# Two-layer trunk with pooling, memory attention and paged latent attention

A Trainium2 kernel in Tile, and a series of changes to it. Each change is traced through the code, then its result is given.

The kernel keeps activations transposed, with features on partitions and 512 sequence columns plus 32 sample columns, and splits fp32 operands into two fp32r parts so that `mm3` forms a product with three matmuls. The first layer joins gated pooling groups with memory attention. The second layer joins memory attention with latent attention, where `step` interleaves paged-cache rounds for the samples with the eight heads and `combine` merges the rounds with the newest tokens. Matmuls and transposes run on the Tensor engine, PSUM evacuation on the Scalar and Vector engines, elementwise work on these and the GpSimd engine, and loads on DMA queues. Tile orders accesses of different engines to the SBUF pools and PSUM banks and gives each tag a fixed number of slots.

## The inputs

The reference program's inputs, by name, type and shape:

~~~text
x_prompt: float32 [1, 512, 1024]
x_sample: float32 [8, 4, 1024]
state_pool: float32 [1, 8, 15, 1024]
cache_ckv: float32 [320, 128, 256]
cache_krope: float32 [320, 128, 64]
cache_mem_k: float32 [2, 8, 256, 4, 128]
cache_mem_v: float32 [2, 8, 256, 4, 128]
page_table: int32 [8, 32]
mem_prompt: float32 [1, 256, 1024]
g_norm: float32 [2, 1024]
w_in_a: float32 [1, 1024, 3072]
w_pool_grp: float32 [1, 4, 256, 256]
pool_scale: float32 [1, 1024]
w_in_b: float32 [1, 1024, 2432]
g_q_latent: float32 [1, 384]
w_q_up: float32 [1, 384, 1536]
g_kv_in: float32 [1024]
w_kv_down: float32 [1024, 320]
g_kv_latent: float32 [256]
w_k_up: float32 [256, 8, 128]
w_v_up: float32 [256, 8, 128]
g_mem: float32 [2, 1024]
w_mem_k: float32 [2, 1024, 512]
w_mem_v: float32 [2, 1024, 512]
w_out: float32 [2, 1536, 1024]
g_final: float32 [1024]
~~~

## The kernel

This version passes the check below. Parts that the changes do not touch are left out, as marked.

~~~python
from contextlib import ExitStack
import concourse.bass as bass
import concourse.tile as tile
from concourse import mybir
from concourse._compat import with_exitstack
F32 = mybir.dt.float32
F32R = mybir.dt.float32r
U32 = mybir.dt.uint32
I32 = mybir.dt.int32
AF = mybir.ActivationFunctionType
ALU = mybir.AluOpType
AX = mybir.AxisListType
P = 128
D = 1024
KD = 8
SEQ = 512
NB = 8
NT = 4
NS = NB * NT
N = SEQ + NS
HALF = N // 2
EPS = 1e-6
MEM_SCALE = 128 ** -0.5
MLA_SCALE = 192 ** -0.5
PAD = 15
ULEN = PAD + SEQ + NB * (PAD + NT)
SOFF = PAD + SEQ
C_ID, C_MASK, C_JSUM, C_SEL = 0, 128, 256, 384
C_NCOS, C_NSIN, C_IFIX, C_MOD, C_TMASK, C_ALL = 416, 448, 480, 544, 546, 550
@with_exitstack
def trunk_kernel(ctx: ExitStack, tc: tile.TileContext, A, O):
    nc = tc.nc
    PSUM = bass.MemoryType.PSUM
    count = [0]
    def nm(s):
        count[0] += 1
        return f"{s}{count[0]}"
    class Pool:
        def __init__(self, name, side, **tags):
            self.cm = tc.tile_pool(name=nm(name), bufs=1, side=side, reuse_waits="tile")
            self.p = self.cm.__enter__()
            self.tags = tags
        def __call__(self, tag, dt=F32, n=None):
            size, bufs = self.tags[tag]
            t = self.p.tile([P, size], dt, tag=tag, name=nm(tag), bufs=bufs)
            return t if n is None else t[:, :n]
        def close(self):
            self.cm.__exit__(None, None, None)
    class Banks:
        def __init__(self, **tags):
            self.cm = tc.tile_pool(name=nm("ps"), bufs=1, space=PSUM, reuse_waits="tile")
            self.p = self.cm.__enter__()
            self.tags = tags
        def __call__(self, tag):
            return self.p.tile([P, 512], F32, tag=tag, name=nm(tag), bufs=self.tags[tag])
        def close(self):
            self.cm.__exit__(None, None, None)
    def fr(ap):
        return ap.bitcast(F32)
    turn = [0]
    def evac(out, src):
        turn[0] += 1
        if turn[0] % 4:
            nc.scalar.copy(out, src)
        else:
            nc.vector.tensor_copy(out, src)
    def split(h, l, src, eng=None):
        nc.scalar.copy(h, src)
        (eng or nc.vector).tensor_tensor(out=l, in0=src, in1=fr(h), op=ALU.subtract)
        return h, l
    def mm3(out, wh, wl, xh, xl, start, stop):
        nc.tensor.matmul(out, lhsT=wh, rhs=xh, start=start, stop=False)
        nc.tensor.matmul(out, lhsT=wh, rhs=xl, start=False, stop=False)
        nc.tensor.matmul(out, lhsT=wl, rhs=xh, start=False, stop=stop)
    const_cm = tc.tile_pool(name="const", bufs=1, side="left")
    const = const_cm.__enter__()
    small = Pool("small", "left", s=(16, 24))
    pr = Pool("pr", "left", r=(N, 1))
    pt = Pool("pt", "left", t=(N, 4))
    pw = Pool("pw", "left", wr=(D, 3), wh=(D, 2), wl=(D, 2))
    ph = Pool("ph", "left", h=(N, 16))
    px = Pool("px", "left", x=(N, 8))
    ps_ = Banks(pa=4, tr=3, ac=1)
    def cst(shape, dt=F32):
        return const.tile(shape, dt, name=nm("c"))
    def st(n):
        return small("s", n=n)
    cp = cst([P, C_ALL])
    ident = cp[:, C_ID : C_ID + P]
    cmask = cp[:, C_MASK : C_MASK + P]
    jsum = cp[:, C_JSUM : C_JSUM + P]
    sel = cp[:, C_SEL : C_SEL + NS]
    ncos = cp[:, C_NCOS : C_NCOS + 32]
    nsin = cp[:, C_NSIN : C_NSIN + 32]
    ifix = cp[:, C_IFIX : C_IFIX + 64].rearrange("p (g c) -> p g c", g=4)
    ones = cst([P, 1])
    nc.gpsimd.memset(ones, 1.0)
    mhalf = cst([P, 16])
    nc.gpsimd.memset(mhalf, -0.5)
    def transpose(out, in_, k=P):
        nc.tensor.transpose(out, in_, ident[:k, :k])
    G_N, G_KV, G_M, G_PS, G_CKV, G_Q, NG = 0, 16, 24, 40, 48, 50, 53
    gT = cst([P, NG])
    nc.sync.dma_start(gT, A["gains"])
    xT = [px("x") for _ in range(KD)]
    first = [pw("wr") for _ in range(2)]
    for k in range(KD):
        nc.sync.dma_start(xT[k], A["x_T"][k])
        if k < 2:
            nc.sync.dma_start(first[k].rearrange("p (k c) -> p k c", k=KD), A["w_in_a"][20 + k])
    nc.sync.dma_start(cp, A["c_pack"])
    def gain(base, k):
        return gT[:, base + k : base + k + 1]
    def rstd_cols(ssq, n, rows, width, r=None):
        v = st(n)
        nc.vector.tensor_scalar(
            out=v[:rows], in0=ssq[:rows], scalar1=1.0 / width, scalar2=EPS, op0=ALU.mult, op1=ALU.add
        )
        r = st(n) if r is None else r
        nc.gpsimd.tensor_tensor(out=r[:rows], in0=v[:rows], in1=mhalf[:rows, :n], op=ALU.pow)
        return r
    def spread(r, bc):
        ps = ps_("tr")
        for j in range(4):
            transpose(ps[:, j * P : (j + 1) * P], r[:, j : j + 1].broadcast_to([P, P]))
        nc.vector.tensor_copy(bc[:, :SEQ], ps)
        ps = ps_("tr")
        transpose(ps[:, :NS], r[:NS, 4:5].broadcast_to([NS, P]), NS)
        nc.vector.tensor_copy(bc[:, SEQ:], ps[:, :NS])
        return bc
    def rstd_from_T(tiles, width, bc):
        acc = pt("t")
        for i, t in enumerate(tiles):
            if i == 0:
                nc.scalar.activation(acc, t, AF.Square)
            else:
                tmp = pt("t")
                nc.scalar.activation(tmp, t, AF.Square)
                nc.vector.tensor_tensor(out=acc, in0=acc, in1=tmp, op=ALU.add)
        ps = ps_("tr")
        for j in range(4):
            nc.tensor.matmul(ps[:, j : j + 1], lhsT=acc[:, j * P : (j + 1) * P], rhs=ones, start=True, stop=True)
        nc.tensor.matmul(ps[:NS, 4:5], lhsT=acc[:, SEQ:], rhs=ones, start=True, stop=True)
        s = st(5)
        nc.vector.memset(s, 1.0)
        nc.vector.tensor_copy(s[:, :4], ps[:, :4])
        nc.vector.tensor_copy(s[:NS, 4:5], ps[:NS, 4:5])
        return spread(rstd_cols(s, 5, P, width), bc)
    def normed(base, also={}, do=None):
        out = []
        for k in range(KD):
# ... lines 152 to 160 left out
    def load_w(src, k, c):
        t = pw("wr")
        v = t[:, : k * c].rearrange("p (k c) -> p k c", k=k)
        nc.sync.dma_start(v, src)
        return t, v
    def split_w(t, k, c, eng=None):
        n = k * c
        h, l = split(pw("wh", F32R, n), pw("wl", F32R, n), t[:, :n], eng)
        return h.rearrange("p (k c) -> p k c", k=k), l.rearrange("p (k c) -> p k c", k=k)
    def products(ps, half, wh, wl, c, xs, ks):
        o = half * HALF
        n = len(ks)
        for i, k in enumerate(ks):
            h, l = xs[k]
            mm3(
                ps, wh[:, i, c], wl[:, i, c], h[:, o : o + HALF], l[:, o : o + HALF], i == 0, i == n - 1
            )
    def proj(wh, wl, c0, cn, xs, ks, done):
        for half in range(2):
            ps = ps_("pa")
            products(ps[:cn, :HALF], half, wh, wl, slice(c0, c0 + cn), xs, ks)
            done(half, ps)
    def unit(w, xs, f, z, part, eng=None):
        t, v = load_w(w[f], KD, P)
        wh, wl = split_w(t, KD, P, eng or nc.gpsimd)
        proj(wh, wl, 0, P, xs, range(KD), lambda half, ps: part(z, half, ps))
        return z
    def scaled(out, half, ps, bc, scale=None, rows=P):
        o = half * HALF
        if scale is None:
# ... lines 191 to 202 left out
    def gate_part(z, half, ps):
# ... lines 204 to 214 left out
        )
    def gate_unit(w, xs, f, z, eng=None):
        return unit(w, xs, f, z, gate_part, eng)
    memr = cst([P, 2])
    def mem_project(l, kvp):
# ... lines 220 to 287 left out
        return res
    def mem_scores(ma, h, qh, ql, kv):
        kh, kl = kv[:2]
        es = []
# ... lines 292 to 306 left out
        return es
    def mem_values(ma, h, es, kv, gate):
        vh, vl = kv[2:]
        po = ps_("pa")
        for m in range(2):
            ps = ps_("tr")
            for i in range(4):
                transpose(ps[:, i * P : (i + 1) * P], es[i // 2][:, i % 2, m * P : (m + 1) * P])
            th, tl = ma("p", F32R), ma("p", F32R)
            split(th, tl, ps)
            c = slice(h * P, (h + 1) * P)
            mm3(po, vh[:, m, c], vl[:, m, c], th, tl, m == 0, m == 1)
        nc.vector.tensor_tensor(out=gate[:, :SEQ], in0=po, in1=gate[:, :SEQ], op=ALU.mult)
    def spread_view(z):
        return z.rearrange("p (h b c) -> p h b c", h=4, c=36)[:, :, :, :NT]
    def mem_sample(l, zp, qz, gates, between):
        ss = ps_("ac")
        for b in range(NB):
            t = zp("cs")
            nc.sync.dma_start(t, A["mem_kT"][l, b].rearrange("p h m -> p (h m)"))
            for h in range(4):
                nc.tensor.matmul(
                    ss[h * NS : (h + 1) * NS, :256],
                    lhsT=qz[:, h * 288 + b * NS : h * 288 + (b + 1) * NS],
                    rhs=t[:, h * 256 : (h + 1) * 256],
                    start=b == 0,
                    stop=b == NB - 1,
                )
        nx, sm, rs = st(1), st(1), st(1)
        nc.vector.tensor_reduce(out=nx, in_=ss[:, :256], axis=AX.X, op=ALU.max, negate=True)
        e = zp("e")
        nc.scalar.activation(e[:, :256], ss[:, :256], AF.Exp, bias=nx, accum_out=sm)
        nc.vector.reciprocal(out=rs, in_=sm)
        nc.vector.tensor_scalar_mul(e[:, :256], e[:, :256], rs)
        between[0]()
        ps = ps_("tr")
        for m in range(2):
            transpose(ps[:, m * P : (m + 1) * P], e[:, m * P : (m + 1) * P])
        ptz = []
        for m in range(2):
            z = zp("z")
            nc.gpsimd.memset(z, 0.0)
            nc.vector.tensor_copy(
                spread_view(z), ps[:, m * P : (m + 1) * P].rearrange("p (h b t) -> p h b t", h=4, b=NB)
            )
            ptz.append(z)
        os_ = ps_("ac")
        for b in range(NB):
            if b == 4:
                between[1]()
            t = zp("cs")
            vv = t.rearrange("p (m f) -> p m f", m=2)
            nc.sync.dma_start(vv, A["cache_mem_v"][l, b].rearrange("(m p) h c -> p m (h c)", p=P))
            for m in range(2):
                for h in range(4):
                    nc.tensor.matmul(
                        os_[h * NS : (h + 1) * NS, :P],
                        lhsT=ptz[m][:, h * 288 + b * NS : h * 288 + (b + 1) * NS],
                        rhs=vv[:, m, h * P : (h + 1) * P],
                        start=b == 0 and m == 0,
                        stop=b == NB - 1 and m == 1,
                    )
        o = zp("e")
        nc.vector.tensor_copy(o[:, :P], os_[:, :P])
        ps = ps_("tr")
        transpose(ps[:, :P], o[:, :P])
        for h in range(4):
            nc.vector.tensor_tensor(
                out=gates[h][:, SEQ:], in0=ps[:, h * NS : (h + 1) * NS], in1=gates[h][:, SEQ:], op=ALU.mult
            )
    def mem_branch(w, xs, f0, l, gates, between):
        kvp = Pool("kvp", "right", kh=(D, 1), kl=(D, 1), vh=(D, 1), vl=(D, 1))
        kv = mem_project(l, kvp)
        zp = Pool("zp", "right", z=(1152, 3), e=(512, 3), p=(512, 4), q=(512, 4), cs=(D, 4))
        qz = zp("z")
        nc.gpsimd.memset(qz, 0.0)
        def q_unit(i):
            def part(q, half, ps):
                o = half * HALF
                n = HALF if half == 0 else SEQ - HALF
                nc.vector.scalar_tensor_tensor(
                    out=q[:, o : o + n],
                    in0=ps[:, :n],
                    scalar=MEM_SCALE,
                    in1=rstd[:, o : o + n],
                    op0=ALU.mult,
                    op1=ALU.mult,
                )
                if half:
                    nc.vector.scalar_tensor_tensor(
                        out=spread_view(qz)[:, i],
                        in0=ps[:, n:HALF].rearrange("p (b t) -> p b t", b=NB),
                        scalar=MEM_SCALE,
                        in1=rstd[:, SEQ:].rearrange("p (b t) -> p b t", b=NB),
                        op0=ALU.mult,
                        op1=ALU.mult,
                    )
            q = unit(w, xs, f0 + i, zp("q"), part)
            return split(zp("q", F32R), zp("q", F32R), q)
        q = q_unit(0)
        between(0)
        for i in range(4):
            es = mem_scores(zp, i, *q, kv)
            if i < 3:
                q = q_unit(i + 1)
                mem_values(zp, i, es, kv, gates[i])
                between(i + 1)
        mem_sample(
            l, zp, qz, gates, (lambda: (between(4), mem_values(zp, 3, es, kv, gates[3])), lambda: between(5))
        )
        zp.close()
        kvp.close()
    wa = A["w_in_a"]
    pg = Pool("pg", "right", g=(N, 13))
    gm, gt = [], [None] * 8
    w0 = Pool("w0", "right", h=(D, 2), l=(D, 2))
    fw = [(w0("h", F32R), w0("l", F32R)) for _ in range(2)]
    def first_w(i, part):
        c = slice(part * 512, part * 512 + 512)
        split(fw[i][0][:, c], fw[i][1][:, c], first[i][:, c])
    hx = normed(G_N, {0: (0, 0), 1: (1, 0), 3: (0, 1), 4: (1, 1)}, first_w)
    fps = [(ps_("pa"), ps_("pa")) for _ in range(2)]
    for k in range(KD):
        for i in range(2):
            wh, wl = (t.rearrange("p (k c) -> p k c", k=KD) for t in fw[i])
            for half in range(2):
                o = half * HALF
                h, l = hx[k]
                mm3(
                    fps[i][half][:, :HALF],
                    wh[:, k, :],
                    wl[:, k, :],
                    h[:, o : o + HALF],
                    l[:, o : o + HALF],
                    k == 0,
                    k == KD - 1,
                )
    rstd = rstd_from_T(xT, D, pr("r"))
    t, v = load_w(wa[22], KD, P)
    wh, wl = split_w(t, KD, P)
    fps.append((ps_("tr"), ps_("ac")))
    for half in range(2):
        products(fps[2][half][:, :HALF], half, wh, wl, slice(0, P), hx, range(KD))
    w0.close()
    for i in range(3):
        gm.append(pg("g"))
        for half in range(2):
            gate_part(gm[i], half, fps[i][half])
    def gate_a(f):
        gt[f] = gate_unit(wa, hx, 8 + f, pg("g"))
    for i in range(3, 4):
        gm.append(gate_unit(wa, hx, 20 + i, pg("g"), nc.vector))
    mem_branch(wa, hx, 16, 0, gm, lambda i: gate_a((6, 7, 4, 5, 2, 3)[i]))
    up = Pool(
        "up", "right", sp=(KD * NB * PAD, 1), us=(PAD + NB * PAD, 2), wg=(512, 2), wh=(512, 2), wl=(512, 2),
        u=(ULEN, 3), v=(ULEN, 3), x=(N, 8),
    )
    sp = up("sp")
    nc.sync.dma_start(sp, A["state_T"])
    def pool_unit(g, i, xs):
        w = 2 << g
        def part(u, half, ps):
            if half == 0:
                nc.gpsimd.memset(u[:, :PAD], 0.0)
                nc.vector.tensor_tensor(out=u[:, PAD : PAD + HALF], in0=ps[:, :HALF], in1=rstd[:, :HALF], op=ALU.mult)
                return
            n = SEQ - HALF
            nc.vector.tensor_tensor(out=u[:, PAD + HALF : SOFF], in0=ps[:, :n], in1=rstd[:, HALF:SEQ], op=ALU.mult)
            nc.vector.tensor_tensor(
                out=u[:, SOFF:].rearrange("p (b s) -> p b s", b=NB)[:, :, PAD:],
                in0=ps[:, n:HALF].rearrange("p (b t) -> p b t", b=NB),
                in1=rstd[:, SEQ:].rearrange("p (b t) -> p b t", b=NB),
                op=ALU.mult,
            )
        f = 2 * g + i
        u = unit(wa, hx, f, up("u"), part)
        su = u[:, SOFF:].rearrange("p (b s) -> p b s", b=NB)
        c = slice(f * NB * PAD, (f + 1) * NB * PAD)
        nc.gpsimd.tensor_copy(su[:, :, :PAD], sp[:, c].rearrange("p (b s) -> p b s", b=NB))
        us = up("us")
        nc.scalar.copy(us[:, :PAD], u[:, SEQ : SEQ + PAD])
        nc.scalar.copy(us[:, PAD:].rearrange("p (b s) -> p b s", b=NB), su[:, :, NT:])
        nc.gpsimd.dma_start(O["pool_T"][f], us)
        cur = u
        for e in range(g + 1):
            d = 1 << e
            nx = up("v")
            lo = 2 * d - 1
            nc.vector.tensor_tensor(out=nx[:, lo:], in0=cur[:, lo:], in1=cur[:, lo - d : ULEN - d], op=ALU.add)
            cur = nx
        nc.vector.tensor_tensor(out=cur[:, PAD : PAD + 16], in0=cur[:, PAD : PAD + 16], in1=ifix[:, g, :], op=ALU.mult)
        p = pt("t")
        nc.vector.scalar_tensor_tensor(
            out=p[:, :SEQ], in0=cur[:, PAD:SOFF], scalar=1.0 / w, in1=u[:, PAD:SOFF], op0=ALU.mult, op1=ALU.subtract
        )
        nc.vector.scalar_tensor_tensor(
            out=p[:, SEQ:].rearrange("p (b t) -> p b t", b=NB),
            in0=cur[:, SOFF:].rearrange("p (b s) -> p b s", b=NB)[:, :, PAD:],
            scalar=1.0 / w,
            in1=su[:, :, PAD:],
            op0=ALU.mult,
            op1=ALU.subtract,
        )
        xs.append(split(up("x", F32R), up("x", F32R), p))
    def pool_mixed(g, xs):
        tg = up("wg")
        nc.sync.dma_start(
            tg.rearrange("p (k d) -> p k d", k=2), A["w_pool_grp"][0, g].rearrange("(k p) d -> p k d", p=P)
        )
        wgh, wgl = split(up("wh", F32R), up("wl", F32R), tg)
        wgh = wgh.rearrange("p (k d) -> p k d", k=2)
        wgl = wgl.rearrange("p (k d) -> p k d", k=2)
        for i in range(2):
            f = 2 * g + i
            def done(half, ps):
                o = half * HALF
                nc.vector.scalar_tensor_tensor(
                    out=gt[f][:, o : o + HALF],
                    in0=ps[:, :HALF],
                    scalar=gain(G_PS, f),
                    in1=gt[f][:, o : o + HALF],
                    op0=ALU.mult,
                    op1=ALU.mult,
                )
            proj(wgh, wgl, i * P, P, xs, range(2), done)
    pooled = {g: [] for g in range(4)}
    for g, f in ((3, None), (2, None), (1, 0), (0, 1)):
        pool_unit(g, 0, pooled[g])
        pool_unit(g, 1, pooled[g])
        if g < 3:
            pool_mixed(g + 1, pooled[g + 1])
        if f is not None:
            gate_a(f)
    pool_mixed(0, pooled[0])
    up.close()
    gh = Pool("gh", "right", h=(N, 12))
    order = [8, 9, 10, 11, 6, 7, 4, 5, 2, 3, 0, 1]
    mixed = {}
    for k in order:
        mixed[k] = split(gh("h", F32R), pg("g", F32R), gm[k - 8] if k >= 8 else gt[k])
    wo = A["w_out_a"]
    for f in range(KD):
        pts = [ps_("pa"), ps_("pa")]
        for s in range(2):
            t = pw("wr")
            nc.sync.dma_start(t[:, :768], wo[f, s].rearrange("p k c -> p (k c)"))
            wh, wl = split_w(t, 6, P, nc.gpsimd)
            for half in range(2):
                o = half * HALF
# ... lines 556 to 587 left out
    dram = ctx.enter_context(tc.tile_pool(name="dram", bufs=1, space=bass.MemoryType.DRAM))
    x1d = dram.tile([4, P, D], F32, name="x1d")
# ... lines 590 to 617 left out
    def rope_T(x, rows, n, tab, tmp):
        cosT, sinT = tab
        sw, y = tmp(), tmp()
        for r in range(0, rows, 64):
            nc.scalar.copy(sw[r : r + 32, :n], x[r + 32 : r + 64, :n])
            nc.vector.tensor_copy(sw[r + 32 : r + 64, :n], x[r : r + 32, :n])
        nc.vector.tensor_tensor(out=sw[:rows, :n], in0=sw[:rows, :n], in1=sinT[:rows, :n], op=ALU.mult)
        nc.vector.tensor_tensor(out=y[:rows, :n], in0=x[:rows, :n], in1=cosT[:rows, :n], op=ALU.mult)
        nc.vector.tensor_tensor(out=y[:rows, :n], in0=y[:rows, :n], in1=sw[:rows, :n], op=ALU.add)
        return y
# ... lines 628 to 642 left out
    for f in range(2):
        nc.vector.tensor_copy(ckT_s[:, f, :], ck[f][:, SEQ:])
    nc.vector.tensor_copy(krT_s, kr[:64, SEQ:])
    ckx = [split(pc("c", F32R), pc("c", F32R), ck[f][:, :SEQ]) for f in range(2)]
    kkh, kkl = pc("c", F32R), pc("c", F32R)
    for r in (0, 64):
        nc.scalar.copy(kkh[r : r + 64, :SEQ], kr[:64, :SEQ])
    for r in (0, 64):
        nc.vector.tensor_tensor(out=kkl[r : r + 64, :SEQ], in0=kr[:64, :SEQ], in1=fr(kkh)[:64, :SEQ], op=ALU.subtract)
    rp.close()
    wb = A["w_in_b"]
    cq = []
    for f in range(3):
        cq.append(unit(wb, hx, f, cr("c"), lambda z, half, ps: scaled(z, half, ps, rstd)))
    rq = rstd_from_T(cq, 384, pc("r"))
    cqs = cst([P, 3, NS])
    cqx = []
    for k in range(3):
        nc.vector.tensor_scalar_mul(cq[k], cq[k], gain(G_Q, k))
        nc.vector.tensor_copy(cqs[:, k, :], cq[k][:, SEQ:])
        cqx.append(split(pc("c", F32R), pc("c", F32R), cq[k][:, :SEQ]))
    cr.close()
    pg = Pool("pg", "right", g=(N, 9))
    pm = Pool("pm", "right", g=(N, 4))
    QT = cst([P, 2, NB, NS])
    Qr = [cst([P, NB, NS]) for i in range(2)]
    for i in range(2):
        nc.gpsimd.memset(Qr[i], 0.0)
    def sample_q():
        sq = Pool("sq", "left", a=(512, 4), w=(2048, 1), wq=(1536, 2))
        ps = ps_("ac")
        for k in range(3):
            t = sq("wq")
            nc.sync.dma_start(t.rearrange("p (f c) -> p f c", f=12), A["w_q"][:, :, k, :])
            for j in range(4):
                nc.tensor.matmul(
                    ps[j * NS : (j + 1) * NS, :384],
# ... lines 680 to 706 left out
        nc.vector.tensor_tensor(out=t2, in0=x2, in1=cb, op=ALU.mult)
        nc.vector.tensor_tensor(out=rv[:, :, 32:], in0=t1, in1=t2, op=ALU.add)
        ps = ps_("tr")
        for hh in range(2):
            transpose(ps[:, hh * P : (hh + 1) * P], q[:, hh * P : (hh + 1) * P])
        transpose(ps[:, 256:384], r[:, :P])
        qn = sq("a")
        nc.vector.tensor_copy(qn[:, :256], ps[:, :256])
        for par in range(2):
            dst = Qr[par][64 * par : 64 * par + 64].rearrange("p b (j h t) -> p j b h t", j=4, h=2)
            for hh in range(2):
                nc.vector.tensor_copy(
                    dst[:, :, :, hh, :],
                    ps[64 * hh : 64 * hh + 64, 256:384].rearrange("p (j b t) -> p j b t", j=4, b=NB),
                )
        v = []
        for k in range(2):
            t = pw("wr")
            nc.sync.dma_start(t, A["w_k_up"][k * P : (k + 1) * P].rearrange("p h c -> p (h c)"))
            v.append(t)
        wv = sq("w").rearrange("p (h c) -> p h c", h=8)
# ... lines 728 to 735 left out
        for hh in range(2):
            for j in range(4):
                nc.tensor.matmul(
                    ps[j * NS : (j + 1) * NS, hh * 256 : (hh + 1) * 256],
                    lhsT=qn[:, hh * P + j * NS : hh * P + (j + 1) * NS],
                    rhs=wv[:, 2 * j + hh, :],
                    start=True,
                    stop=True,
                )
        ql = sq("a")
# ... lines 746 to 751 left out
                c = (hh * 2 + k) * P
                nc.vector.tensor_copy(
                    QT[:, k].rearrange("p b (j h t) -> p j b h t", j=4, h=2)[:, :, :, hh, :],
                    ps[:, c : c + P].rearrange("p (j b t) -> p j b t", j=4, b=NB),
                )
        sq.close()
    sample_q()
    gt = [None] * 8
    def gate_b(f):
        gt[f] = gate_unit(wb, hx, 3 + f, pg("g"), nc.vector if f > 5 else None)
    gm = [gate_unit(wb, hx, 15 + i, pm("g")) for i in range(4)]
    mem_branch(wb, hx, 11, 1, gm, gate_b)
    gs = cst([P, 12, NS])
    gmd = dram.tile([4, P, SEQ], F32, name="gmd")
    for h in range(4):
        nc.gpsimd.tensor_copy(gs[:, 8 + h, :], gm[h][:, SEQ:])
        nc.gpsimd.dma_start(gmd[h], gm[h][:, :SEQ])
    pm.close()
    ps_.close()
    ps_ = Banks(pa=1, tr=5, ac=2)
    pro = Pool("pro", "right", kr=(512, 4), kt=(512, 6), rt=(512, 3), os=(2048, 1), c=(96, 3))
    nats = Pool("nats", "right", nat=(2048, 4))
    idx = cst([P, 160], U32)
    with_pages = pt("t", I32)[:, :160]
    nc.sync.dma_start(with_pages[:, :32], A["page_rows"].unsqueeze(1).broadcast_to([8, 16, 32]))
    nc.sync.dma_start(with_pages[:, 32:], A["page_pairs"].unsqueeze(1).broadcast_to([2, 64, 128]))
    for c, size, n in ((slice(0, 32), 16.0, 0), (slice(32, 160), 64.0, 1)):
        nc.vector.tensor_scalar(
            out=idx[:, c],
            in0=with_pages[:, c],
            scalar1=size,
            scalar2=cp[:, C_MOD + n : C_MOD + n + 1],
            op0=ALU.mult,
            op1=ALU.add,
        )
    ckv_rows = A["cache_ckv"].rearrange("n (r s) c -> (n r) (s c)", s=8)
    stats_m = cst([P, NB])
    stats_s = cst([P, NB])
    ostore = pro("os").rearrange("p (b c) -> p b c", b=NB)
    part_of = {}
    def round_scores(b, r):
        nat, krt = [], []
        for hr in range(2):
            col = b * 4 + r * 2 + hr
            t, tr = nats("nat"), pro("kr")
            off = bass.IndirectOffsetOnAxis(ap=idx[:, col : col + 1], axis=0)
            nc.gpsimd.indirect_dma_start(out=t, out_offset=None, in_=ckv_rows, in_offset=off)
            for i in range(4):
                c = 32 + col * 4 + i
                off = bass.IndirectOffsetOnAxis(ap=idx[:, c : c + 1], axis=0)
                nc.gpsimd.indirect_dma_start(
                    out=tr[:, i * P : (i + 1) * P], out_offset=None, in_=A["krope_T"], in_offset=off
                )
            nat.append(t.rearrange("p (s c) -> p s c", s=8))
            krt.append(tr.rearrange("p (g q i r) -> p g q i r", g=4, q=4, i=2))
        ss = ps_("ac")
        for ih in range(2):
            kt = {}
            for k in range(2):
                for hr in range(2):
                    ps = ps_("tr")
                    for par in range(2):
                        for i in range(2):
                            c = (par * 2 + i) * P
                            transpose(ps[:, c : c + P], nat[hr][:, 4 * ih + 2 * i + par, k * P : (k + 1) * P])
                    x = pro("kt")
                    evac(x, ps)
                    kt[hr, k] = x
            o = ss[:, ih * 256 : (ih + 1) * 256]
            for k in range(2):
                for j in range(4):
                    nc.tensor.matmul(
                        o[j * NS : (j + 1) * NS, :],
                        lhsT=QT[:, k, b, :],
                        rhs=kt[j // 2, k][:, j % 2 * 256 : (j % 2 + 1) * 256],
                        start=k == 0,
                        stop=False,
                    )
            for f in range(2):
                for j in range(4):
                    nc.tensor.matmul(
                        o[j * NS : (j + 1) * NS, :].rearrange("p (i g f r) -> p f g i r", i=2, g=4, f=2)[:, f],
                        lhsT=Qr[f][:, b, :],
                        rhs=krt[j // 2][:, :, 2 * ih + j % 2],
                        start=False,
                        stop=f == 1,
                    )
        nx, sm = st(1), st(1)
        nc.vector.tensor_reduce(out=nx, in_=ss, axis=AX.X, op=ALU.max, negate=True)
        e = pro("rt")
        nc.scalar.activation(e, ss, AF.Exp, bias=nx, accum_out=sm)
        return b, r, nat, e, nx, sm
    def round_values(b, r, nat, e, nx, sm):
        ps = ps_("tr")
        for i in range(4):
            transpose(ps[:, i * P : (i + 1) * P], e[:, i * P : (i + 1) * P])
        pT = pro("rt")
        evac(pT, ps)
        po = ps_("ac")
        for i in range(4):
            for j in range(4):
                hr, par = j // 2, j % 2
                nc.tensor.matmul(
                    po[j * NS : (j + 1) * NS, :256],
                    lhsT=pT[:, i * P + j * NS : i * P + (j + 1) * NS],
                    rhs=nat[hr][:, 2 * i + par, :],
                    start=i == 0,
                    stop=i == 3,
                )
        if r == 0:
            nc.scalar.copy(ostore[:, b, :], po[:, :256])
            part_of[b] = nx, sm
            return
        nx0, sm0 = part_of.pop(b)
        mn = stats_m[:, b : b + 1]
        nc.vector.tensor_tensor(out=mn, in0=nx0, in1=nx, op=ALU.min)
        w = st(4)
        nc.vector.tensor_tensor(out=w[:, 0:1], in0=mn, in1=nx0, op=ALU.subtract)
        nc.vector.tensor_tensor(out=w[:, 1:2], in0=mn, in1=nx, op=ALU.subtract)
        nc.scalar.activation(w[:, 2:4], w[:, 0:2], AF.Exp)
        sc = stats_s[:, b : b + 1]
        nc.vector.tensor_tensor(out=sc, in0=sm0, in1=w[:, 2:3], op=ALU.mult)
        nc.vector.scalar_tensor_tensor(out=sc, in0=sm, scalar=w[:, 3:4], in1=sc, op0=ALU.mult, op1=ALU.add)
        nc.vector.tensor_scalar_mul(ostore[:, b, :], ostore[:, b, :], w[:, 2:3])
        nc.vector.scalar_tensor_tensor(
            out=ostore[:, b, :], in0=po[:, :256], scalar=w[:, 3:4], in1=ostore[:, b, :], op0=ALU.mult, op1=ALU.add
        )
    rounds = [(b, r) for b in range(NB) for r in range(2)]
    going = []
    def step():
        if going:
            round_values(*going.pop())
        if rounds:
            going.append(round_scores(*rounds.pop(0)))
    for f in range(6, 8):
        step()
        gate_b(f)
    step()
    ph.close()
    pw.close()
    pat = Pool(
        "pat", "left", tab=(512, 2), qw=(384, 1), qh=(384, 2), ql=(384, 2), wu=(512, 1), wuh=(512, 2), wul=(512, 2),
        vx=(D, 2), kx=(512, 4), qr=(512, 4), e0=(128, 1), e1=(256, 1), e2=(384, 1), e3=(512, 1), p=(512, 4), q=(512, 5),
    )
    tab = [pat("tab"), pat("tab")]
    nc.sync.dma_start(tab[0], A["c_cos"][:, :SEQ])
    nc.sync.dma_start(tab[1], A["c_sin"][:, :SEQ])
    def pair_weights(src, j):
        t = pat("wu")
        nc.sync.dma_start(
            t.rearrange("p (k c) -> p k c", k=2),
            src[:, 2 * j : 2 * j + 2, :].rearrange("(k p) h c -> p k (h c)", p=P),
        )
        h, l = split(pat("wuh", F32R), pat("wul", F32R), t)
        return h.rearrange("p (k c) -> p k c", k=2), l.rearrange("p (k c) -> p k c", k=2)
    def values(j):
        wh, wl = pair_weights(A["w_v_up"], j)
        vh = pat("vx", F32R).rearrange("p (s c) -> p s c", s=4)
        vl = pat("vx", F32R).rearrange("p (s c) -> p s c", s=4)
        for s0 in range(0, 4, 2):
            ps = ps_("pa").rearrange("p (s c) -> p s c", s=2)
            for s in range(2):
                c = slice((s0 + s) * P, (s0 + s + 1) * P)
                for k in range(2):
                    h, l = ckx[k]
                    mm3(ps[:, s, :], h[:, c], l[:, c], wh[:, k, :], wl[:, k, :], k == 0, k == 1)
            split(vh[:, s0 : s0 + 2, :], vl[:, s0 : s0 + 2, :], ps)
        return vh, vl
    def q_proj(f, out):
# ... lines 921 to 930 left out
        return out
    def q_rope(j):
        x = q_proj(3 * j + 2, pt("t", n=SEQ))
        y = rope_T(x, P, SEQ, tab, lambda: pt("t", n=SEQ))
        res = []
        for hh in range(2):
            a, b = 64 * hh, 64 * (1 - hh)
            s = pat("qr", F32R)
            nc.scalar.copy(s[a : a + 64, :], y[a : a + 64, :])
            nc.vector.tensor_tensor(
                out=s[b : b + 64, :], in0=y[a : a + 64, :], in1=fr(s)[a : a + 64, :], op=ALU.subtract
            )
            res.append(s)
        return res
    def head_inputs(h, wk):
        hh = h % 2
        c2 = slice(hh * P, (hh + 1) * P)
        q = q_proj(3 * (h // 2) + hh, pat("q"))
        qh, ql = split(pat("q", F32R), pat("q", F32R), q)
        ps = ps_("pa")
        for k in range(2):
            mm3(ps, wk[0][:, k, c2], wk[1][:, k, c2], ckx[k][0], ckx[k][1], k == 0, k == 1)
        kh, kl = split(pat("kx", F32R), pat("kx", F32R), ps)
        return qh, ql, kh, kl
    def head_scores(qr, qh, ql, kh, kl):
        es = []
        for i in range(4):
            n = (i + 1) * P
            c = slice(i * P, n)
            ps = ps_("tr")
            mm3(ps[:, :n], qh[:, c], ql[:, c], kh[:, :n], kl[:, :n], True, False)
            nc.tensor.matmul(ps[:, :n], lhsT=qr[:, c], rhs=kkh[:, :n], start=False, stop=False)
            nc.tensor.matmul(ps[:, :n], lhsT=qr[:, c], rhs=kkl[:, :n], start=False, stop=True)
            nc.vector.tensor_tensor(out=ps[:, c], in0=ps[:, c], in1=cmask, op=ALU.add)
            nx, sm, rs = st(1), st(1), st(1)
            nc.vector.tensor_reduce(out=nx, in_=ps[:, :n], axis=AX.X, op=ALU.max, negate=True)
            e = pat(f"e{i}")
            nc.scalar.activation(e, ps[:, :n], AF.Exp, bias=nx, accum_out=sm)
            nc.vector.reciprocal(out=rs, in_=sm)
            nc.vector.tensor_scalar_mul(e, e, rs)
            es.append(e)
        return es
    def head_values(h, es, vx, gate):
        c2 = slice(h % 2 * P, (h % 2 + 1) * P)
        po = ps_("pa")
        for j in range(4):
            n = (4 - j) * P
            ps = ps_("tr")
            for i in range(j, 4):
                transpose(ps[:, (i - j) * P : (i - j + 1) * P], es[i][:, j * P : (j + 1) * P])
            th, tl = pat("p", F32R), pat("p", F32R)
            split(th[:, :n], tl[:, :n], ps[:, :n])
            mm3(po[:, j * P :], vx[0][:, j, c2], vx[1][:, j, c2], th[:, :n], tl[:, :n], j == 0, j == 3)
        nc.vector.tensor_tensor(out=gate[:, :SEQ], in0=po, in1=gate[:, :SEQ], op=ALU.mult)
    def combine():
        ps = ps_("tr")
        sv = ps[:NS, :NS].rearrange("p (b t) -> p b t", b=NB)
        for b in range(NB):
            for k in range(2):
                nc.tensor.matmul(
                    sv[:, b, :], lhsT=QT[:, k, b, :], rhs=ckT_s[:, k, b * NT : (b + 1) * NT], start=k == 0, stop=False
                )
            nc.tensor.matmul(
                sv[:, b, :], lhsT=Qr[0][:64, b, :], rhs=krT_s[:, b * NT : (b + 1) * NT], start=False, stop=True
            )
        w = pro("c")
        tail = w[:NS, :NS].rearrange("p (b t) -> p b t", b=NB)
        nc.vector.tensor_tensor(
            out=tail,
            in0=sv,
            in1=cp[:NS, C_TMASK : C_TMASK + NT].unsqueeze(1).broadcast_to([NS, NB, NT]),
            op=ALU.add,
        )
        tst = w[:NS, 64:80]
        nc.vector.tensor_reduce(out=tst[:, :NB], in_=tail, axis=AX.X, op=ALU.max, negate=True)
        nc.vector.tensor_tensor(out=tail, in0=tail, in1=tst[:, :NB].unsqueeze(2).broadcast_to([NS, NB, NT]), op=ALU.add)
        nc.scalar.activation(w[:NS, :NS], w[:NS, :NS], AF.Exp)
        nc.vector.tensor_reduce(out=tst[:, NB:], in_=tail, axis=AX.X, op=ALU.add)
        L = P + NS
# ... lines 1010 to 1013 left out
        transpose(ps[:NB, L + P : 2 * L], tst[:, NB:], NS)
        ms = pro("kt")
        nc.vector.tensor_copy(ms[:NB, : 2 * L], ps[:NB, : 2 * L])
        m, s = ms[:NB, :L], ms[:NB, L : 2 * L]
# ... lines 1018 to 1085 left out
        for k in range(2):
            for h2 in range(2):
                v[k, h2] = pro("kr")
                src = A["w_v_up"][k * P : (k + 1) * P, h2 * 4 : h2 * 4 + 4, :]
                tc.keep_in_program_order(nc.gpsimd.dma_start(v[k, h2], src.rearrange("p h c -> p (h c)")))
        po = ps_("tr")
        for h2 in range(2):
            for k in range(2):
                for j in range(4):
# ... lines 1095 to 1101 left out
                    )
        ov = pro("kt")
        nc.vector.tensor_copy(ov[:, :256], po[:, :256])
        ps = ps_("tr")
        for h2 in range(2):
            transpose(ps[:, h2 * P : (h2 + 1) * P], ov[:, h2 * P : (h2 + 1) * P])
        for h in range(8):
            nc.vector.tensor_tensor(
                out=gt[h][:, SEQ:], in0=ps[:, h * NS : (h + 1) * NS], in1=gt[h][:, SEQ:], op=ALU.mult
            )
    def start(h):
        if h % 2 == 0:
            pairs[h // 2] = q_rope(h // 2), pair_weights(A["w_k_up"], h // 2)
        return head_inputs(h, pairs[h // 2][1])
    pairs = {}
    x = start(0)
    vx = values(0)
    for h in range(8):
        if h == 7:
            ps_.close()
            nats.close()
            ps_ = Banks(oa=5, pa=1, tr=2)
            fw = Pool("fw", "right", wr=(D, 2), wh=(D, 2), wl=(D, 2), gm=(512, 1), ml=(512, 4))
            combine()
        step()
        nx = start(h + 1) if h < 7 else None
        es = head_scores(pairs[h // 2][0][h % 2], *x)
        x = nx
        step()
        head_values(h, es, vx, gt[h])
        if h % 2 and h < 7:
            vx = values((h + 1) // 2)
    pat.close()
    fin = Pool(
        "fin", "left", x=(D, 4), g=(D, 1), gs=(256, 1), j=(512, 2), wr=(D, 3), wh=(D, 3), wl=(D, 3),
    )
    x1n = []
    for j in range(4):
        t = fin("x")
        nc.sync.dma_start(t, x1d[j])
        x1n.append(t)
    gfin = fin("g")
    nc.sync.dma_start(gfin, A["g_final"].unsqueeze(0).broadcast_to([P, D]))
    gfs = fin("gs")
    for j in range(4):
        nc.sync.dma_start(
            gfs[j * NS : (j + 1) * NS, :].rearrange("p (f c) -> p f c", f=2),
            A["g_final"].rearrange("(f j c) -> j f c", f=2, j=4)[j].unsqueeze(0).broadcast_to([NS, 2, P]),
        )
    mixed = {}
    for k in (8, 9, 10, 11, 0, 1, 2, 3, 4, 5, 6, 7):
        if k >= 8:
            t = fw("gm")
            nc.sync.dma_start(t, gmd[k - 8])
            mixed[k] = split(pc("c", F32R), fw("ml", F32R), t)
        else:
# ... lines 1158 to 1179 left out
        def run(j):
            c = slice(j * P, (j + 1) * P)
            for s, wh, wl in ready:
                for i, k in enumerate(order[s]):
                    h, l = mixed[k]
                    mm3(pts[j], h[:, c], l[:, c], wh[:, i, :], wl[:, i, :], s == 0 and i == 0, s == 5 and i == 1)
# ... lines 1186 to 1239 left out
_INS = [
# ... lines 1241 to 1243 left out
_OUTS = [
# ... lines 1245 to 1312 left out
def kernel(**inputs):
# ... lines 1314 to 1322 left out
    for n, a in arrays.items():
        feeds[f"in_{n}"] = a
        ins[n] = nc.dram_tensor(f"in_{n}", a.shape, mybir.dt.from_np(a.dtype), kind="ExternalInput").ap()
    for n, shape in _OUTS:
        outs[n] = nc.dram_tensor(f"out_{n}", shape, F32, kind="ExternalOutput").ap()
# ... lines 1328 to 1347 left out
~~~

## The check

Each version is built for the chip and then run in the instruction-level simulator with its race detector on. The run must end, and the outputs must be finite and agree with the reference within bounds. A version can fail by a data race (a PSUM bank conflict among them), a semaphore race, a deadlock, NaN or inf, wrong values, a read of memory that it has not written, or a refusal by the build. The simulator fills memory that was never written with NaN and refuses most reads of bytes that still belong to an earlier tile. Tile gives a tile its slot at its first write; tiles of one tag take their slots in the order in which the code first writes them, while other ready work may be reordered; a deadlock over slots is found when the kernel is built.

## Change 1, to the kernel above

~~~diff
--- before.py
+++ after.py
@@ -26,7 +26,7 @@
 ULEN = PAD + SEQ + NB * (PAD + NT)
 SOFF = PAD + SEQ
 C_ID, C_MASK, C_JSUM, C_SEL = 0, 128, 256, 384
-C_NCOS, C_NSIN, C_IFIX, C_MOD, C_TMASK, C_ALL = 416, 448, 480, 544, 546, 550
+C_NCOS, C_NSIN, C_IFIX, C_MOD, C_TMASK, C_ALL = 416, 448, 480, 544, 545, 549
 @with_exitstack
 def trunk_kernel(ctx: ExitStack, tc: tile.TileContext, A, O):
     nc = tc.nc
@@ -60,7 +60,7 @@
     turn = [0]
     def evac(out, src):
         turn[0] += 1
-        if turn[0] % 4:
+        if turn[0] % 2:
             nc.scalar.copy(out, src)
         else:
             nc.vector.tensor_copy(out, src)
~~~

The change moves `C_TMASK` from column 546 to 545 and shortens `C_ALL` to 549, and it makes `evac` alternate evenly between the Scalar and Vector engines. Two things are to be checked: whether columns `C_MOD` and `C_MOD + 1` of `cp`, read for `idx`, hold their own offsets apart from the `C_TMASK` columns, and whether each tile that `evac` fills is complete before a matmul reads it.

The loop that fills `idx` passes `cp[:, C_MOD + n : C_MOD + n + 1]` as `scalar2` with `n` 0 and 1, so it reads columns 544 and 545. The second use scales `page_pairs`, broadcast to `[2, 64, 128]`, by 64.0, so column 545 must hold row offsets 0 to 63, twice over the partitions. `combine` adds `cp[:NS, C_TMASK : C_TMASK + NT]` to `sv`, now columns 545 to 548. Column 545 must therefore be an offset for one reader and an additive mask term, which keeps or removes a score, for the other. One number per partition cannot be both.

`evac` fills 512 columns with one copy, on an engine that can read PSUM, and Tile makes a matmul that reads them wait for that copy. Alternating engines harms nothing.

If column 545 holds mask terms, `krope_T` is gathered at wrong rows. If it holds offsets, row p of the tail gets p added to its first key's score before the softmax. Either way the sample attention is wrong.

Verdict: it gives wrong values.

Result: the version gave wrong values.

~~~text
output 0 (1, 512, 1024): relative error 6.509e-06 (under 2e-2 is asked for); farthest at (0, 35, 842): 5.198533535003662 for 5.199498176574707
output 1 (8, 4, 1024): relative error 2.702e-01 (under 2e-2 is asked for); farthest at (1, 2, 532): 8.240118980407715 for -2.6406662464141846
output 2 (1, 1, 15, 1024): relative error 4.394e-07 (under 2e-2 is asked for); farthest at (0, 0, 0, 1020): -8.909116744995117 for -8.909124374389648
output 3 (1, 8, 15, 1024): relative error 3.784e-07 (under 2e-2 is asked for); farthest at (0, 4, 13, 855): 8.028544425964355 for 8.028535842895508
output 4 (1, 512, 256): relative error 1.378e-06 (under 2e-2 is asked for); farthest at (0, 126, 38): 18.107580184936523 for 18.107484817504883
[cut]
~~~

## Change 2, to the kernel above

~~~diff
--- before.py
+++ after.py
@@ -891,7 +891,7 @@
     pw.close()
     pat = Pool(
         "pat", "left", tab=(512, 2), qw=(384, 1), qh=(384, 2), ql=(384, 2), wu=(512, 1), wuh=(512, 2), wul=(512, 2),
-        vx=(D, 2), kx=(512, 4), qr=(512, 4), e0=(128, 1), e1=(256, 1), e2=(384, 1), e3=(512, 1), p=(512, 4), q=(512, 5),
+        vx=(D, 2), kx=(512, 2), qr=(512, 2), e0=(128, 1), e1=(256, 1), e2=(384, 1), e3=(512, 1), p=(512, 4), q=(512, 4),
     )
     tab = [pat("tab"), pat("tab")]
     nc.sync.dma_start(tab[0], A["c_cos"][:, :SEQ])
@@ -1109,14 +1109,14 @@
             nc.vector.tensor_tensor(
                 out=gt[h][:, SEQ:], in0=ps[:, h * NS : (h + 1) * NS], in1=gt[h][:, SEQ:], op=ALU.mult
             )
-    def start(h):
+    for h in range(8):
         if h % 2 == 0:
-            pairs[h // 2] = q_rope(h // 2), pair_weights(A["w_k_up"], h // 2)
-        return head_inputs(h, pairs[h // 2][1])
-    pairs = {}
-    x = start(0)
-    vx = values(0)
-    for h in range(8):
+            j = h // 2
+            qr = q_rope(j)
+            wk = pair_weights(A["w_k_up"], j)
+        x = head_inputs(h, wk)
+        if h % 2 == 0:
+            vx = values(j)
         if h == 7:
             ps_.close()
             nats.close()
@@ -1124,13 +1124,9 @@
             fw = Pool("fw", "right", wr=(D, 2), wh=(D, 2), wl=(D, 2), gm=(512, 1), ml=(512, 4))
             combine()
         step()
-        nx = start(h + 1) if h < 7 else None
-        es = head_scores(pairs[h // 2][0][h % 2], *x)
-        x = nx
+        es = head_scores(qr[h % 2], *x)
         step()
         head_values(h, es, vx, gt[h])
-        if h % 2 and h < 7:
-            vx = values((h + 1) // 2)
     pat.close()
     fin = Pool(
         "fin", "left", x=(D, 4), g=(D, 1), gs=(256, 1), j=(512, 2), wr=(D, 3), wh=(D, 3), wl=(D, 3),
~~~

The change prepares each head's inputs and each pair's values in that head's own iteration instead of one head ahead, and cuts the slots of `kx`, `qr` and `q`. Two things are to be checked: whether four `q` slots and two `kx` and `qr` slots cover all tiles live at once, and whether everything head 7 uses after `ps_.close()` and `nats.close()` lies outside those pools.

`head_inputs` takes three `q` tiles: the `q_proj` output, last read by the `split` that follows, and `qh` and `ql`, last read by `head_scores(qr[h % 2], *x)` in the same iteration. At most three are live against four slots, and the next head's `q` writes come later in the code. `kh` and `kl` fill the two `kx` slots and end in the same call. `q_rope(j)` fills two `qr` slots, one read by each head of the pair, both before the next pair's `q_rope`. The `vx` slots are refilled by the next pair's `values`, after the odd head's `head_values`. No slot waits on a later instruction.

Three `step` calls precede the loop and heads 0 to 6 make fourteen, seventeen in all. `rounds` has sixteen entries, so the sixteenth call issues the last `round_scores` and the seventeenth its `round_values`. No `nat` tile is needed at head 7, and its own steps find both lists empty. `x`, `vx` and `qr` lie in `pat`, with `x` computed before `ps_.close()`, and `gt[7]` lies in `pg`. Later banks come from `Banks(oa=5, pa=1, tr=2)`.

Verdict: it passes the check.

Result: the version passed the check.

## Change 3, on top of change 2

~~~diff
--- before.py
+++ after.py
@@ -60,7 +60,7 @@
     turn = [0]
     def evac(out, src):
         turn[0] += 1
-        if turn[0] % 4:
+        if turn[0] % 2:
             nc.scalar.copy(out, src)
         else:
             nc.vector.tensor_copy(out, src)
@@ -350,10 +350,9 @@
                 spread_view(z), ps[:, m * P : (m + 1) * P].rearrange("p (h b t) -> p h b t", h=4, b=NB)
             )
             ptz.append(z)
+        between[1]()
         os_ = ps_("ac")
         for b in range(NB):
-            if b == 4:
-                between[1]()
             t = zp("cs")
             vv = t.rearrange("p (m f) -> p m f", m=2)
             nc.sync.dma_start(vv, A["cache_mem_v"][l, b].rearrange("(m p) h c -> p m (h c)", p=P))
@@ -412,7 +411,7 @@
                 mem_values(zp, i, es, kv, gates[i])
                 between(i + 1)
         mem_sample(
-            l, zp, qz, gates, (lambda: (between(4), mem_values(zp, 3, es, kv, gates[3])), lambda: between(5))
+            l, zp, qz, gates, (lambda: mem_values(zp, 3, es, kv, gates[3]), lambda: between(4))
         )
         zp.close()
         kvp.close()
@@ -441,13 +440,13 @@
                     k == 0,
                     k == KD - 1,
                 )
-    rstd = rstd_from_T(xT, D, pr("r"))
     t, v = load_w(wa[22], KD, P)
     wh, wl = split_w(t, KD, P)
     fps.append((ps_("tr"), ps_("ac")))
     for half in range(2):
         products(fps[2][half][:, :HALF], half, wh, wl, slice(0, P), hx, range(KD))
     w0.close()
+    rstd = rstd_from_T(xT, D, pr("r"))
     for i in range(3):
         gm.append(pg("g"))
         for half in range(2):
@@ -456,7 +455,7 @@
         gt[f] = gate_unit(wa, hx, 8 + f, pg("g"))
     for i in range(3, 4):
         gm.append(gate_unit(wa, hx, 20 + i, pg("g"), nc.vector))
-    mem_branch(wa, hx, 16, 0, gm, lambda i: gate_a((6, 7, 4, 5, 2, 3)[i]))
+    mem_branch(wa, hx, 16, 0, gm, lambda i: gate_a((6, 7, 4, 5, 2)[i]))
     up = Pool(
         "up", "right", sp=(KD * NB * PAD, 1), us=(PAD + NB * PAD, 2), wg=(512, 2), wh=(512, 2), wl=(512, 2),
         u=(ULEN, 3), v=(ULEN, 3), x=(N, 8),
@@ -530,14 +529,12 @@
                 )
             proj(wgh, wgl, i * P, P, xs, range(2), done)
     pooled = {g: [] for g in range(4)}
-    for g, f in ((3, None), (2, None), (1, 0), (0, 1)):
+    for g, f in ((3, 3), (2, 0), (1, 1), (0, None)):
         pool_unit(g, 0, pooled[g])
         pool_unit(g, 1, pooled[g])
-        if g < 3:
-            pool_mixed(g + 1, pooled[g + 1])
         if f is not None:
             gate_a(f)
-    pool_mixed(0, pooled[0])
+        pool_mixed(g, pooled[g])
     up.close()
     gh = Pool("gh", "right", h=(N, 12))
     order = [8, 9, 10, 11, 6, 7, 4, 5, 2, 3, 0, 1]
@@ -758,7 +755,7 @@
     sample_q()
     gt = [None] * 8
     def gate_b(f):
-        gt[f] = gate_unit(wb, hx, 3 + f, pg("g"), nc.vector if f > 5 else None)
+        gt[f] = gate_unit(wb, hx, 3 + f, pg("g"))
     gm = [gate_unit(wb, hx, 15 + i, pm("g")) for i in range(4)]
     mem_branch(wb, hx, 11, 1, gm, gate_b)
     gs = cst([P, 12, NS])
@@ -769,7 +766,7 @@
     pm.close()
     ps_.close()
     ps_ = Banks(pa=1, tr=5, ac=2)
-    pro = Pool("pro", "right", kr=(512, 4), kt=(512, 6), rt=(512, 3), os=(2048, 1), c=(96, 3))
+    pro = Pool("pro", "right", kr=(512, 4), kt=(512, 5), rt=(512, 3), os=(2048, 1), c=(96, 3))
     nats = Pool("nats", "right", nat=(2048, 4))
     idx = cst([P, 160], U32)
     with_pages = pt("t", I32)[:, :160]
@@ -883,10 +880,9 @@
             round_values(*going.pop())
         if rounds:
             going.append(round_scores(*rounds.pop(0)))
-    for f in range(6, 8):
+    for f in range(5, 8):
         step()
         gate_b(f)
-    step()
     ph.close()
     pw.close()
     pat = Pool(
~~~

The change alternates `evac` evenly, reschedules gate units, `pool_mixed` calls and a `step`, computes the first `rstd` after the third gate's products, and gives `kt` five slots. Two things are to be checked: whether `rstd_from_T` can get its `tr` banks while `fps[2]` holds one, and whether every `gt` entry is produced before `pool_mixed` or a later reader uses it.

`Banks(pa=4, tr=3, ac=1)` has three `tr` banks, and `fps[2]` keeps one until `gate_part` reads it after `rstd_from_T`. `rstd_from_T` takes one `tr` tile for its column sums, last read by `nc.vector.tensor_copy(s[:NS, 4:5], ps[:NS, 4:5])`. `spread` then takes two in turn. The sums and the first of these fit the two free banks, and the second takes the bank the sums left, because slots come from the free ones. No copy in that chain waits for `fps[2]`.

`mem_branch` calls `between` with 0 to 4, so `(6, 7, 4, 5, 2)[i]` produces those five gates. `pool_mixed(g, ...)` reads `gt[2 * g]` and `gt[2 * g + 1]`: 6 and 7 first, then 4 and 5. `gate_a(3)` runs in the first trip, before group 1 reads 2 and 3. `gate_a(0)` and `gate_a(1)` precede group 0. In the second layer `gate_b` receives 0 to 4 there and 5 to 7 from `for f in range(5, 8)`, all before `head_values` and `combine`. That loop now makes all three steps that precede the heads. In `round_scores` each `ih` fills four `kt` tiles and reads them before the code fills the next four, so five slots cover them.

Verdict: it passes the check.

Result: the version passed the check.

## Change 4, on top of change 3

~~~diff
--- before.py
+++ after.py
@@ -529,12 +529,13 @@
                 )
             proj(wgh, wgl, i * P, P, xs, range(2), done)
     pooled = {g: [] for g in range(4)}
-    for g, f in ((3, 3), (2, 0), (1, 1), (0, None)):
+    for g, f in ((3, None), (2, 3), (1, 0), (0, 1)):
         pool_unit(g, 0, pooled[g])
         pool_unit(g, 1, pooled[g])
         if f is not None:
+            pool_mixed(g + 1, pooled[g + 1])
             gate_a(f)
-        pool_mixed(g, pooled[g])
+    pool_mixed(0, pooled[0])
     up.close()
     gh = Pool("gh", "right", h=(N, 12))
     order = [8, 9, 10, 11, 6, 7, 4, 5, 2, 3, 0, 1]
@@ -662,9 +663,7 @@
     pg = Pool("pg", "right", g=(N, 9))
     pm = Pool("pm", "right", g=(N, 4))
     QT = cst([P, 2, NB, NS])
-    Qr = [cst([P, NB, NS]) for i in range(2)]
-    for i in range(2):
-        nc.gpsimd.memset(Qr[i], 0.0)
+    Qr = cst([P, NB, NS])
     def sample_q():
         sq = Pool("sq", "left", a=(512, 4), w=(2048, 1), wq=(1536, 2))
         ps = ps_("ac")
@@ -710,7 +709,7 @@
         qn = sq("a")
         nc.vector.tensor_copy(qn[:, :256], ps[:, :256])
         for par in range(2):
-            dst = Qr[par][64 * par : 64 * par + 64].rearrange("p b (j h t) -> p j b h t", j=4, h=2)
+            dst = Qr[64 * par : 64 * par + 64].rearrange("p b (j h t) -> p j b h t", j=4, h=2)
             for hh in range(2):
                 nc.vector.tensor_copy(
                     dst[:, :, :, hh, :],
@@ -828,8 +827,8 @@
                 for j in range(4):
                     nc.tensor.matmul(
                         o[j * NS : (j + 1) * NS, :].rearrange("p (i g f r) -> p f g i r", i=2, g=4, f=2)[:, f],
-                        lhsT=Qr[f][:, b, :],
-                        rhs=krt[j // 2][:, :, 2 * ih + j % 2],
+                        lhsT=Qr[64 * f : 64 * f + 64, b, :],
+                        rhs=krt[j // 2][64 * f : 64 * f + 64, :, 2 * ih + j % 2],
                         start=False,
                         stop=f == 1,
                     )
@@ -987,7 +986,7 @@
                     sv[:, b, :], lhsT=QT[:, k, b, :], rhs=ckT_s[:, k, b * NT : (b + 1) * NT], start=k == 0, stop=False
                 )
             nc.tensor.matmul(
-                sv[:, b, :], lhsT=Qr[0][:64, b, :], rhs=krT_s[:, b * NT : (b + 1) * NT], start=False, stop=True
+                sv[:, b, :], lhsT=Qr[:64, b, :], rhs=krT_s[:, b * NT : (b + 1) * NT], start=False, stop=True
             )
         w = pro("c")
         tail = w[:NS, :NS].rearrange("p (b t) -> p b t", b=NB)
~~~

The change delays each `pool_mixed` by one group and replaces two zero-padded `Qr` tiles with one tile whose 64-partition halves feed separate matmuls. Two things are to be checked: whether `sample_q` writes every element of `Qr` that matmuls read now that the memset is gone, and whether the `f` = 0 and `f` = 1 matmuls, on different array rows, can write one bank of `ss` without colliding.

`Qr` has 128 partitions of `NB * NS` = 256 elements. For each `par`, `dst` covers 64 partitions, and each `hh` writes 4 x 8 x 4 = 128 elements on each of them. Two `hh` and two `par` cover the whole tile, so the memset is not needed.

In `round_scores`, `lhsT=Qr[64 * f : 64 * f + 64, b, :]` contracts 64 rows, from partition 0 for `f` = 0 and from partition 64 for `f` = 1. These are different row tiles of the array. For one `j` both write `o[j * NS : (j + 1) * NS, :]`, the same 32 partitions of the single bank `ss`, 128 columns each. That the column sets are disjoint does not matter: the Trainium skill's page "PSUM — Partial Sum Buffer" states that writes from different row tiles of one tiling mode to one bank and quadrant collide.

Between `f` = 0 and `f` = 1 at `j` = 0 stand only the matmuls of `j` = 1 to 3, on the same queue. Matmuls in different row groups run concurrently, and no other engine touches `ss` until `tensor_reduce`, so nothing makes the second write wait for the first. They race.

Verdict: it fails with a data race.

Result: the version failed with a data race.

~~~text
PsumBankConflict: PSUM bank conflict (core 0): PE WRITE(ac996_5716) and the earlier PE WRITE(ac996_5716) both use PSUM bank 0, partitions 0-31, and nothing orders them: the earlier instruction is PE instruction #3547 and engine PE is only synchronized with PE instructions through #3537. PSUM collision: two Tensor Engine matmuls from different row tiles (stationary operands at SBUF partitions 0 and 64, tiling mode 64x32) write the same PSUM bank quadrant (partitions 0-31 and 0-31) without ordering. The PE array runs different row tiles of one tiling mode concurrently; on trn2 this is NRT error 1004 (PSUM_COLLISION) at 4 or more fp32 columns per matmul and silently wrong sums at 1-2 columns. Order the two with a semaphore wait, or put them on different banks. (neuron-cc's scheduler fences such pairs, in a pass concourse does not run; Tile serializes the accesses to each PSUM bank.)
[cut]
~~~

## Change 5, on top of change 3

~~~diff
--- before.py
+++ after.py
@@ -26,7 +26,7 @@
 ULEN = PAD + SEQ + NB * (PAD + NT)
 SOFF = PAD + SEQ
 C_ID, C_MASK, C_JSUM, C_SEL = 0, 128, 256, 384
-C_NCOS, C_NSIN, C_IFIX, C_MOD, C_TMASK, C_ALL = 416, 448, 480, 544, 546, 550
+C_NCOS, C_NSIN, C_IFIX, C_MOD, C_TMASK, C_ALL = 416, 448, 480, 544, 545, 549
 @with_exitstack
 def trunk_kernel(ctx: ExitStack, tc: tile.TileContext, A, O):
     nc = tc.nc
@@ -86,6 +86,7 @@
     def st(n):
         return small("s", n=n)
     cp = cst([P, C_ALL])
+    nc.gpsimd.dma_start(cp, A["c_pack"])
     ident = cp[:, C_ID : C_ID + P]
     cmask = cp[:, C_MASK : C_MASK + P]
     jsum = cp[:, C_JSUM : C_JSUM + P]
@@ -108,7 +109,6 @@
         nc.sync.dma_start(xT[k], A["x_T"][k])
         if k < 2:
             nc.sync.dma_start(first[k].rearrange("p (k c) -> p k c", k=KD), A["w_in_a"][20 + k])
-    nc.sync.dma_start(cp, A["c_pack"])
     def gain(base, k):
         return gT[:, base + k : base + k + 1]
     def rstd_cols(ssq, n, rows, width, r=None):
@@ -529,12 +529,13 @@
                 )
             proj(wgh, wgl, i * P, P, xs, range(2), done)
     pooled = {g: [] for g in range(4)}
-    for g, f in ((3, 3), (2, 0), (1, 1), (0, None)):
+    for g, f in ((3, None), (2, 3), (1, 0), (0, 1)):
         pool_unit(g, 0, pooled[g])
         pool_unit(g, 1, pooled[g])
         if f is not None:
+            pool_mixed(g + 1, pooled[g + 1])
             gate_a(f)
-        pool_mixed(g, pooled[g])
+    pool_mixed(0, pooled[0])
     up.close()
     gh = Pool("gh", "right", h=(N, 12))
     order = [8, 9, 10, 11, 6, 7, 4, 5, 2, 3, 0, 1]
~~~

The change loads `cp` earlier from the GpSimd queue, moves `C_TMASK` to 545 and `C_ALL` to 549, and delays each `pool_mixed` by one group. Two things are to be checked: whether the eight `x` slots of `up` hold all `pooled` tiles live at once, and whether columns `C_MOD` and `C_MOD + 1`, read for `idx`, hold their own offsets apart from the `C_TMASK` columns.

Each `pool_unit` ends with `split(up("x", F32R), up("x", F32R), p)`, so a group holds four `x` tiles. With mixing one group late, groups 3 and 2 hold eight together, and `x=(N, 8)` has eight slots. `pool_mixed(g + 1, pooled[g + 1])` then reads the older four before the next group's first split, and the same count repeats down to group 0. `gate_a(3)` also precedes `pool_mixed(1, ...)`. This place holds.

`idx[:, 32:160]` is `page_pairs` times 64.0 plus `cp[:, C_MOD + n : C_MOD + n + 1]` with `n` = 1, which is column 545. It indexes `krope_T`, so the column must hold each partition's row, 0 to 63, within its block. `combine` adds `cp[:NS, C_TMASK : C_TMASK + NT]` to the tail scores, and `C_TMASK` is now 545 as well.

`cp` is filled once, so both readers get the same number. As a mask term it sends the gather to wrong rows. As an offset it shifts the first tail score of rows 0 to 31 by 0 to 31. The sample rows come out wrong under either content.

Verdict: it gives wrong values.

Result: the version gave wrong values.

~~~text
output 0 (1, 512, 1024): relative error 9.163e-06 (under 2e-2 is asked for); farthest at (0, 35, 842): 5.198533535003662 for 5.199777126312256
output 1 (8, 4, 1024): relative error 2.702e-01 (under 2e-2 is asked for); farthest at (1, 2, 532): 8.240118980407715 for -2.6406660079956055
output 2 (1, 1, 15, 1024): relative error 6.022e-07 (under 2e-2 is asked for); farthest at (0, 0, 0, 1002): 6.304284572601318 for 6.304299831390381
output 3 (1, 8, 15, 1024): relative error 3.790e-07 (under 2e-2 is asked for); farthest at (0, 3, 11, 322): 6.886709690093994 for 6.886700630187988
output 4 (1, 512, 256): relative error 1.864e-06 (under 2e-2 is asked for); farthest at (0, 42, 122): 2.601294994354248 for 2.601487636566162
[cut]
~~~
